# Up-projection chunks of the PEER stage: deeper ring of split weights, earlier row load, reordered GpSimd work

A Trainium2 kernel in raw Bass, reviewed for correctness before it was run.

## The reference

~~~python
import math
import jax, jax.numpy as jnp
from jax import lax
import numpy as np
D_MODEL = 1024
BATCH = 1
SEQ = 1024
DEPTH = 1
ATTN_HEADS = 8
ATTN_HEAD_DIM = 64
ATTN_V_DIM = 2 * ATTN_HEAD_DIM
ROPE_THETA = 500000.0
ROPE_DIM = ATTN_HEAD_DIM // 4
Q_BLOCK = 128
GMLP_WIDTH = D_MODEL
GMLP_GROUPS = 8
GMLP_GROUP_DIM = GMLP_WIDTH // GMLP_GROUPS
GMLP_CHUNK = 128
PEER_HEADS = 8
PEER_KEYS = 128
PEER_EXPERTS = PEER_KEYS * PEER_KEYS
PEER_TOPK = 16
PEER_QDIM = 256
PEER_HALF = PEER_QDIM // 2
PEER_TOKEN_BLOCK = 128
NORM_EPS = 1e-6
N_MOD = 6
Q_COLS = ATTN_HEADS * 2 * ATTN_HEAD_DIM
K_COLS = ATTN_HEADS * 2 * ATTN_HEAD_DIM
V_COLS = ATTN_HEADS * ATTN_V_DIM
Z_COLS = 2 * GMLP_WIDTH
GATE_COLS = 2 * D_MODEL
IN_COLS = Q_COLS + K_COLS + V_COLS + Z_COLS + GATE_COLS
SPLITS = [Q_COLS, Q_COLS + K_COLS, Q_COLS + K_COLS + V_COLS, Q_COLS + K_COLS + V_COLS + Z_COLS]
kernel_name = "hybrid_diffattn_gmlp_peer_encoder"
def rms_norm(x, g):
    xf = x.astype(jnp.float32)
    y = xf * lax.rsqrt(jnp.mean(xf * xf, axis=-1, keepdims=True) + NORM_EPS)
    return (y * g.astype(jnp.float32)).astype(x.dtype)
def layer_norm(x, g, b):
    xf = x.astype(jnp.float32)
    mu = jnp.mean(xf, axis=-1, keepdims=True)
    var = jnp.mean(jnp.square(xf - mu), axis=-1, keepdims=True)
    y = (xf - mu) * lax.rsqrt(var + NORM_EPS)
    return (y * g.astype(jnp.float32) + b.astype(jnp.float32)).astype(x.dtype)
def rope_tables(positions, dtype):
    inv_freq = ROPE_THETA ** (-jnp.arange(0, ROPE_DIM, 2, dtype=jnp.float32) / ROPE_DIM)
    ang = positions.astype(jnp.float32)[..., None] * inv_freq
    return (jnp.cos(ang)[:, :, None, None, :].astype(dtype),
            jnp.sin(ang)[:, :, None, None, :].astype(dtype))
def partial_rope(t, cos, sin):
    half = ROPE_DIM // 2
    r1 = t[..., :half]
    r2 = t[..., half:ROPE_DIM]
    return jnp.concatenate([r1 * cos - r2 * sin, r2 * cos + r1 * sin, t[..., ROPE_DIM:]], axis=-1)
def diff_attention(q, k, v, lam):
    B, S = q.shape[0], q.shape[1]
    nb = S // Q_BLOCK
    scale = ATTN_HEAD_DIM ** -0.5
    qb = (q * scale).reshape(B, nb, Q_BLOCK, ATTN_HEADS, 2, ATTN_HEAD_DIM).transpose(1, 0, 2, 3, 4, 5)
    def block(qi):
        s = jnp.einsum('bqhtd,bkhtd->bhtqk', qi, k).astype(jnp.float32)
        p = jax.nn.softmax(s, axis=-1)
        a = p[:, :, 0] - lam * p[:, :, 1]
        return jnp.einsum('bhqk,bkhe->bqhe', a.astype(v.dtype), v)
    o = lax.map(block, qb)
    return o.transpose(1, 0, 2, 3, 4).reshape(B, S, ATTN_HEADS, ATTN_V_DIM)
def spatial_gating(z, ln_g, ln_b, w_s, b_s):
    u, v = jnp.split(z, 2, axis=-1)
    v = layer_norm(v, ln_g, ln_b)
    B, S = v.shape[0], v.shape[1]
    vc = v.reshape(B, S // GMLP_CHUNK, GMLP_CHUNK, GMLP_GROUPS, GMLP_GROUP_DIM)
    sv = jnp.einsum('gpq,bcqgh->bcpgh', w_s, vc) + b_s.T[None, None, :, :, None]
    return u * sv.reshape(B, S, GMLP_WIDTH)
def peer(h, w_q, sub_keys, exp_u, exp_v):
    B, S, D = h.shape
    q = (h @ w_q).reshape(B, S, PEER_HEADS, 2, PEER_HALF)
    s = jnp.einsum('bshtd,htnd->bshtn', q, sub_keys).astype(jnp.float32)
    s_top, i_top = lax.top_k(s, PEER_TOPK)
    cand = s_top[..., 0, :, None] + s_top[..., 1, None, :]
    cand_idx = i_top[..., 0, :, None] * PEER_KEYS + i_top[..., 1, None, :]
    cand = cand.reshape(B, S, PEER_HEADS, PEER_TOPK * PEER_TOPK)
    cand_idx = cand_idx.reshape(B, S, PEER_HEADS, PEER_TOPK * PEER_TOPK)
    best, sel = lax.top_k(cand, PEER_TOPK)
    idx = jnp.take_along_axis(cand_idx, sel, axis=-1)
    g = jax.nn.softmax(best, axis=-1).astype(h.dtype)
    T = B * S
    E = PEER_HEADS * PEER_TOPK
    nb = T // PEER_TOKEN_BLOCK
    xt = h.reshape(nb, PEER_TOKEN_BLOCK, D)
    it = idx.reshape(nb, PEER_TOKEN_BLOCK, E)
    gt = g.reshape(nb, PEER_TOKEN_BLOCK, E)
    def block(args):
        xb, ib, gb = args
        u = exp_u[ib]
        a = jax.nn.gelu(jnp.einsum('td,ted->te', xb, u)) * gb
        return jnp.einsum('te,ted->td', a, exp_v[ib])
    y = lax.map(block, (xt, it, gt))
    return y.reshape(B, S, D)
def setup_inputs(seed: int = 0) -> dict:
    key = jax.random.key(seed)
    ks = jax.random.split(key, 32)
    f32 = jnp.float32
    L, D = DEPTH, D_MODEL
    def nrm(k, shape, std):
        return jax.random.normal(k, shape, f32) * std
    def gain(k, shape):
        return 1.0 + 0.02 * jax.random.normal(k, shape, f32)
    x = jax.random.normal(ks[0], (BATCH, SEQ, D), f32)
    c = jax.random.normal(ks[1], (BATCH, D), f32)
    offset = jax.random.randint(ks[2], (BATCH, 1), 0, 1024, dtype=jnp.int32)
    positions = jnp.arange(SEQ, dtype=jnp.int32)[None, :] + offset
    return {
        "x": x,
        "c": c,
        "positions": positions,
        "w_ada": nrm(ks[3], (L, D, N_MOD * D), 0.5 * D ** -0.5),
        "b_ada": nrm(ks[4], (L, N_MOD * D), 0.02),
        "g_pre_mix": gain(ks[5], (L, D)),
        "g_post_mix": gain(ks[6], (L, D)),
        "w_in": nrm(ks[7], (L, D, IN_COLS), D ** -0.5),
        "lambda_q1": nrm(ks[8], (L, ATTN_HEAD_DIM), 0.1),
        "lambda_k1": nrm(ks[9], (L, ATTN_HEAD_DIM), 0.1),
        "lambda_q2": nrm(ks[10], (L, ATTN_HEAD_DIM), 0.1),
        "lambda_k2": nrm(ks[11], (L, ATTN_HEAD_DIM), 0.1),
        "g_subln": gain(ks[12], (L, ATTN_V_DIM)),
        "w_attn_branch": nrm(ks[13], (L, V_COLS, D), V_COLS ** -0.5),
        "gmlp_ln_g": gain(ks[14], (L, GMLP_WIDTH)),
        "gmlp_ln_b": nrm(ks[15], (L, GMLP_WIDTH), 0.02),
        "w_spatial": nrm(ks[16], (L, GMLP_GROUPS, GMLP_CHUNK, GMLP_CHUNK), GMLP_CHUNK ** -0.5),
        "b_spatial": gain(ks[17], (L, GMLP_GROUPS, GMLP_CHUNK)),
        "w_gmlp_branch": nrm(ks[18], (L, GMLP_WIDTH, D), GMLP_WIDTH ** -0.5),
        "w_out": nrm(ks[19], (L, D, D), D ** -0.5),
        "g_pre_ffn": gain(ks[20], (L, D)),
        "g_post_ffn": gain(ks[21], (L, D)),
        "w_peer_q": nrm(ks[22], (L, D, PEER_HEADS * PEER_QDIM), D ** -0.5),
        "peer_sub_keys": nrm(ks[23], (L, PEER_HEADS, 2, PEER_KEYS, PEER_HALF), PEER_HALF ** -0.5),
        "peer_u": nrm(ks[24], (L, PEER_EXPERTS, D), D ** -0.5),
        "peer_v": nrm(ks[25], (L, PEER_EXPERTS, D), PEER_HEADS ** -0.5),
    }
def reference(x, c, positions, w_ada, b_ada, g_pre_mix, g_post_mix, w_in,
              lambda_q1, lambda_k1, lambda_q2, lambda_k2, g_subln, w_attn_branch,
              gmlp_ln_g, gmlp_ln_b, w_spatial, b_spatial, w_gmlp_branch, w_out,
              g_pre_ffn, g_post_ffn, w_peer_q, peer_sub_keys, peer_u, peer_v):
    B, S, D = x.shape
    cos, sin = rope_tables(positions, x.dtype)
    c_act = jax.nn.silu(c)
    for l in range(DEPTH):
        mod = c_act @ w_ada[l] + b_ada[l]
        sh1, sc1, gt1, sh2, sc2, gt2 = [m[:, None, :] for m in jnp.split(mod, N_MOD, axis=-1)]
        h = rms_norm(x, g_pre_mix[l]) * (1.0 + sc1) + sh1
        p = h @ w_in[l]
        q, k, v, z, gates = jnp.split(p, SPLITS, axis=-1)
        q = partial_rope(q.reshape(B, S, ATTN_HEADS, 2, ATTN_HEAD_DIM), cos, sin)
        k = partial_rope(k.reshape(B, S, ATTN_HEADS, 2, ATTN_HEAD_DIM), cos, sin)
        v = v.reshape(B, S, ATTN_HEADS, ATTN_V_DIM)
        lambda_init = 0.8 - 0.6 * math.exp(-0.3 * l)
        lam = (jnp.exp(jnp.sum(lambda_q1[l].astype(jnp.float32) * lambda_k1[l].astype(jnp.float32)))
               - jnp.exp(jnp.sum(lambda_q2[l].astype(jnp.float32) * lambda_k2[l].astype(jnp.float32)))
               + lambda_init)
        o = diff_attention(q, k, v, lam)
        o = rms_norm(o, g_subln[l]) * (1.0 - lambda_init)
        y_attn = o.reshape(B, S, V_COLS) @ w_attn_branch[l]
        sg = spatial_gating(jax.nn.gelu(z), gmlp_ln_g[l], gmlp_ln_b[l], w_spatial[l], b_spatial[l])
        y_gmlp = sg @ w_gmlp_branch[l]
        gate_a, gate_g = jnp.split(jax.nn.sigmoid(gates), 2, axis=-1)
        mix = (gate_a * y_attn + gate_g * y_gmlp) @ w_out[l]
        x = x + gt1 * rms_norm(mix, g_post_mix[l])
        h2 = rms_norm(x, g_pre_ffn[l]) * (1.0 + sc2) + sh2
        y = peer(h2, w_peer_q[l], peer_sub_keys[l], peer_u[l], peer_v[l])
        x = x + gt2 * rms_norm(y, g_post_ffn[l])
    return x
_drawn_inputs = setup_inputs
def setup_inputs(seed=0):
    import zlib
    import numpy as np
    out = dict(_drawn_inputs(seed))
    spreads = {}
    factors = {'lambda_k1': 6.761,
     'lambda_q2': 7.069,
     'g_subln': 2.896,
     'gmlp_ln_g': 2.996,
     'gmlp_ln_b': 2.927,
     'b_spatial': 3.056,
     'g_post_ffn': 8.0}
    for name, (base, spread) in spreads.items():
        noise = np.random.default_rng([zlib.crc32(name.encode()), seed]).standard_normal(out[name].shape)
        drawn = base * np.exp(spread * noise) if base else spread * noise
        out[name] = __import__('jax').numpy.asarray(drawn.astype(out[name].dtype))
    for name, factor in factors.items():
        out[name] = (out[name] * factor).astype(out[name].dtype)
    return out
~~~

## The kernel before

This version passed the check below.

Parts that the change does not touch are left out, as marked.

~~~python
import math
from contextlib import ExitStack
import numpy as np
import concourse.bass as bass
from concourse import mybir
F32 = mybir.dt.float32
F32R = mybir.dt.float32r
F16 = mybir.dt.float16
I32 = mybir.dt.int32
U32 = mybir.dt.uint32
ALU = mybir.AluOpType
ACT = mybir.ActivationFunctionType
AXX = mybir.AxisListType.X
P = 128
T = 1024
D = 1024
KT = D // P
TB = T // P
HALF = 512
HEADS = 8
MAP_DIM = 64
TOPK = 16
SIDES = 2 * HEADS
KEYS = 128
NMOD = 6 * KT
EPS = 1e-6
LAMBDA_INIT = 0.8 - 0.6 * math.exp(-0.3 * 0)
SCALE = MAP_DIM ** -0.5
ROPE_DIM = MAP_DIM // 4
ROPE_THETA = 500000.0
LOWEST = -3.0e38
WEIGHT_SCALE = 2.0 ** 14
ND = 4
NG = TB - ND
EARLY_DOTS = 144
Q0, K0, V0, ZU0, ZV0, GA0, GG0 = 0, 8, 16, 24, 32, 40, 48
class Layer:
# ... lines 38 to 41 left out
    def sb(self, ctx, name, shape, dt=F32):
        return ctx.enter_context(self.nc.sbuf_tensor(name, shape, dt))
    def sem(self, name):
        self.stage_sems.append(self.nc.alloc_semaphore(name=name))
# ... lines 46 to 51 left out
    def scratch(self, name, shape):
        return self.nc.dram_tensor(name, shape, F32, kind="Internal").ap()
    def build(self):
        nc = self.nc
        with self.ctx:
# ... lines 57 to 65 left out
            self.psum = c.enter_context(nc.psum_tensor("psum", [P, 8, HALF], F32))
# ... lines 67 to 77 left out
            with ExitStack() as acts:
# ... lines 79 to 105 left out
                lists = [far.enter_context(nc.sbuf_tensor(name, [P, NG, P], dt, side="right"))
                         for name, dt in (("expert_at", U32), ("expert_of", U32), ("weight_of", F32))]
                lists.append(far.enter_context(nc.sbuf_tensor("dots", [P, 2, P], F32, side="right")))
# ... lines 109 to 115 left out
    def conditioning(self, x):
        nc, a = self.nc, self.a
        NBUF = 4
        NOW = 2 * KT
# ... lines 120 to 129 left out
        with ExitStack() as s:
# ... lines 131 to 140 left out
            NSMALL = 9
# ... lines 142 to 473 left out
    def attention(self, h_hi, h_lo):
# ... lines 475 to 480 left out
        KK, QQ, VV = range(3)
        TILE0 = (K0, Q0, V0)
        HALVES = [(i, half) for i in (KK, QQ, VV) for half in range(2)]
        BPH = TB
# ... lines 485 to 504 left out
        with ExitStack() as c:
# ... lines 506 to 544 left out
            PROJECTS = {b: b for b in range(6)}
            PREPARES = {b: b - 1 for b in range(1, 7)}
            SPLITS = {0: (QQ, 0), 2: (VV, 0), 4: (KK, 1)}
            with nc.Block() as block:
# ... lines 549 to 558 left out
                def _(act):
                    def split_weights(g, i):
                        r = g.ring(i)
                        act.wait_ge(w_loaded[r], g.loads(i))
                        act.wait_ge(projected, g.at(6, 2 * i + 2))
                        act.activation(flat(w_hi, r), raw[:], ACT.Copy).then_inc(w_hi_done, 1)
                    def copy(g, e):
                        act.wait_ge(projected, g.at(6, e + 5))
                        act.wait_ge(x_split, g.at(6, e + 5))
                        act.activation(plain[:, e % 2], job, ACT.Copy).then_inc(copied, 1)
                    def high(g, e):
                        i, half = HALVES[e]
                        if i == VV:
                            act.wait_ge(prepared, g.at(6, e + 1))
                            act.activation(v_hi[:, g.par, cols(half)], job, ACT.Copy).then_inc(x_hi_done, 1)
                        else:
                            act.wait_ge(rope, g.at(12, 3 * e + 3))
# ... lines 576 to 589 left out
                    def turned_hi(h, b):
# ... lines 591 to 593 left out
                        act.activation(a_hi[:, :, (b % 4) * P:(b % 4 + 1) * P], turned.rearrange("p (k q) -> p k q", q=P),
                                       ACT.Copy).then_inc(a_hi_done, 1)
                    def out(h, half):
                        act.wait_ge(out_summed, h.at(2, half + 2))
                        act.wait_ge(stored[1 - half], h.at(16, 16 + 16 * half))
                        act.activation(o[:], o_acc, ACT.Copy).then_inc(out_copied, 1)
                        act.wait_ge(out_copied, h.at(2, half + 2))
                        act.dma_start(self.o_scr[bass.ds(h.at(1, 0), 1), :, cols(half)].rearrange("o p n -> (o p) n"),
# ... lines 602 to 638 left out
                def _(dve):
# ... lines 640 to 643 left out
                    def split_weights(g, i):
                        r = g.ring(i)
                        dve.wait_ge(w_hi_done, g.at(3, i + 1))
                        dve.tensor_tensor(flat(w_lo, r), raw[:], flat(w_hi, r).bitcast(F32), ALU.subtract).then_inc(w_split, 1)
                    def swing(g, e):
                        i, half = HALVES[e]
# ... lines 650 to 687 left out
                    def turned_lo(h, b):
                        dve.wait_ge(a_hi_done, h.at(BPH, b + 1))
                        q = slice((b % 4) * P, (b % 4 + 1) * P)
                        dve.tensor_tensor(a_lo[:, :, q], turned.rearrange("p (k q) -> p k q", q=P),
                                          a_hi[:, :, q].bitcast(F32), ALU.subtract).then_inc(a_split, 1)
                    def body(h, g):
                        for b in range(BPH):
# ... lines 695 to 812 left out
    def gmlp_and_gates(self, h_hi, h_lo):
        nc, a, ps = self.nc, self.a, self.psum
        GATES = 2 * KT
        TILES = 2 * KT + GATES
        MADE = NMOD - 2 * GATES
# ... lines 818 to 825 left out
        with ExitStack() as c:
# ... lines 827 to 893 left out
            with nc.Block() as block:
# ... lines 895 to 900 left out
                def _(dve):
                    dve.wait_ge(mean_done, 1)
                    for k in range(KT):
                        dve.tensor_tensor(zv[:, k], zv[:, k], ps[:, 0:2].rearrange("p b t -> p (b t)"), ALU.subtract).then_inc(centred, 1)
                    dve.wait_ge(dotted, GATES + 2)
                    dve.tensor_tensor(self.mod[:, MADE:NMOD], self.mod[:, MADE:NMOD], self.b_ada[:, MADE:NMOD], ALU.add).then_inc(chain, 1)
                    dve.wait_ge(chain, 2)
                    K = KT
# ... lines 909 to 916 left out
    def spatial(self, zv, rstd, w, bias, tables):
        nc, a, ps = self.nc, self.a, self.psum
        G = KT
# ... lines 920 to 936 left out
        with ExitStack() as c:
# ... lines 938 to 944 left out
            with nc.Block() as block:
# ... lines 946 to 967 left out
                def _(act):
                    act.wait_ge(tables, 32)
                    act.activation(w_hi[:], w[:], ACT.Copy).then_inc(w_hi_done, 1)
                    def affine(j, s):
                        act.wait_ge(normed, j + 1)
                        act.activation(v[:, s], v[:, s], ACT.Identity, bias=ln_b[:, bass.ds(j, 1)], scale=ln_g[:, bass.ds(j, 1)]).then_inc(affined, 1)
                    def high(j, s):
                        act.wait_ge(v_turned, j + 1)
                        act.wait_ge(mixed, j + 1)
                        act.activation(v_hi[:, s], turned[s], ACT.Copy).then_inc(v_hi_done, 1)
                    affine(0, 0)
                    affine(1, 1)
# ... lines 980 to 986 left out
                def _(dve):
                    dve.sem_inc(gated, 2)
                    dve.sem_inc(biased, 2)
                    dve.wait_ge(w_hi_done, 1)
                    dve.tensor_tensor(w_lo[:], w[:], w_hi[:].bitcast(F32), ALU.subtract).then_inc(w_split, 1)
                    def norm(j, s):
                        dve.tensor_tensor(v[:, s], zv[:, bass.ds(j, 1)].rearrange("p o t -> p (o t)"), rstd[:], ALU.mult).then_inc(normed, 1)
                    def low(j, s):
                        dve.wait_ge(v_hi_done, j + 1)
                        dve.tensor_tensor(v_lo[:, s], turned[s], v_hi[:, s].bitcast(F32), ALU.subtract).then_inc(v_split, 1)
                    def finish(j, s):
                        dve.wait_ge(mixed, j + 3)
# ... lines 999 to 1051 left out
    def head_norm(self, o, hi, lo):
# ... lines 1053 to 1064 left out
        with ExitStack() as c:
            sq = self.sb(c, "head_sq", [P, 2, T])
            token = self.sb(c, "head_token", [P, HEADS * TB])
            with nc.Block() as block:
# ... lines 1069 to 1073 left out
                def _(act):
# ... lines 1075 to 1081 left out
                    for h in range(HEADS):
                        act.wait_ge(normed, h + 1)
                        act.activation(hi[:, h], o[:, h], ACT.Copy).then_inc(hi_done, 1)
                @block.tensor
                def _(pe):
# ... lines 1087 to 1095 left out
                def _(dve):
# ... lines 1097 to 1107 left out
                    for h in range(HEADS):
# ... lines 1109 to 1114 left out
                        dve.wait_ge(hi_done, h + 1)
                        dve.tensor_tensor(lo[:, h], o[:, h], hi[:, h].bitcast(F32), ALU.subtract).then_inc(lo_done, 1)
    def load_gates(self, gate, first, g_loaded, also=lambda pool, it, s: None):
        def program(pool, emptied):
# ... lines 1119 to 1125 left out
    def attention_branch(self, wide, x_hi, x_lo, sg_hi, sg_lo):
# ... lines 1127 to 1132 left out
        with ExitStack() as c:
            gate = self.sb(c, "attn_gate", [P, 2, T])
            raw = self.sb(c, "attn_sg_raw", [P, 2, T])
            def act_out(act, j, s, acc, emptied):
                act.wait_ge(sg_loaded[s], j * 8 + (16 - 8 * s))
                act.activation(column(sg_hi, j), raw[:, s], ACT.Copy).then_inc(sg_hi_done, 1)
            def dve_out(dve, j, s, acc, emptied):
                dve.wait_ge(g_loaded[s], j * 8 + (16 - 8 * s))
                dve.tensor_tensor(column(wide, j), acc, gate[:, s], ALU.mult).then_inc(emptied, 1)
                dve.wait_ge(sg_hi_done, j + 1)
                dve.tensor_tensor(column(sg_lo, j), raw[:, s], column(sg_hi, j).bitcast(F32), ALU.subtract).then_inc(sg_split, 1)
            def load_sg(pool, it, s):
                pool.wait_ge(sg_split, it * 2 + (s + 1))
# ... lines 1146 to 1153 left out
    def spatial_branch(self, wide, x_hi, x_lo, m_hi, m_lo):
# ... lines 1155 to 1159 left out
        with ExitStack() as c:
            gate = self.sb(c, "spat_gate", [P, 2, T])
            term = self.sb(c, "spat_term", [P, 2, T])
            def act_out(act, j, s, acc, emptied):
                act.wait_ge(added, j + 1)
                act.activation(column(m_hi, j), column(wide, j), ACT.Copy).then_inc(m_hi_done, 1)
            def dve_out(dve, j, s, acc, emptied):
                dve.wait_ge(g_loaded[s], j * 8 + (16 - 8 * s))
# ... lines 1168 to 1170 left out
                dve.wait_ge(m_hi_done, j + 1)
                dve.tensor_tensor(column(m_lo, j), column(wide, j), column(m_hi, j).bitcast(F32), ALU.subtract).then_inc(m_split, 1)
            self.projection("spat", self.a["w_gmlp"], 0, x_hi, x_lo, KT, act_out=act_out, dve_out=dve_out,
                            pool_program=self.load_gates(gate, KT, g_loaded))
    def out_projection(self, wide, m_hi, m_lo, total):
        squared = self.sem("out_squared")
        summed = self.sem("out_summed")
        with ExitStack() as c:
            sq = self.sb(c, "out_sq", [P, 2, T])
            def act_out(act, j, s, acc, emptied):
                act.wait_ge(summed, j + 1)
                act.activation(sq[:, s], acc, ACT.Square).then_inc(squared, 1)
                act.activation(wide[:, bass.ds(j, 1)].rearrange("p o t -> p (o t)"), acc, ACT.Copy).then_inc(emptied, 1)
            def dve_out(dve, j, s, acc, emptied):
                dve.wait_ge(squared, j + 1)
# ... lines 1186 to 1240 left out
    def finish(self, wide):
        with ExitStack() as c:
            x1 = self.sb(c, "x_out", [P, KT, T])
            self.add_normed("final", wide, self.coef[:, 3 * KT:4 * KT], self.x1_scr.rearrange("k p t -> p k t"), x1,
                            self.a["out"].rearrange("(k p) t -> p k t", p=P))
    def route(self, h2_hi, h2_lo, lists):
        with ExitStack() as c:
            vals = self.sb(c, "top_vals", [P, TB, SIDES, TOPK])
# ... lines 1249 to 1254 left out
            self.stage_end()
    def token_rows(self, h2_hi, h2_lo):
        nc, ps = self.nc, self.psum
        turned = self.sem("rows_turned")
        copied = self.sem("rows_copied")
        stored = [self.sem(f"rows_stored{s}") for s in range(2)]
        with ExitStack() as c:
            rows = self.sb(c, "h2_rows", [P, 2, D])
            to = [ps[:, 2 * s:2 * s + 2].rearrange("p b t -> p (b t)") for s in range(2)]
            with nc.Block() as block:
# ... lines 1265 to 1276 left out
                def _(act):
                    for g in range(NG):
                        act.wait_ge(turned, g + 1)
                        if g >= 2:
                            act.wait_ge(stored[g % 2], 16 * (g // 2))
                        act.activation(rows[:, g % 2], to[g % 2], ACT.Copy).then_inc(copied, 1)
                        act.wait_ge(copied, g + 1)
                        act.dma_start(self.h2_scr[g], rows[:, g % 2]).then_inc(stored[g % 2], 16)
                    for s in range(2):
                        act.wait_ge(stored[s], 16 * (NG // 2))
    def side_tops(self, h2_hi, h2_lo, vals, idxs):
# ... lines 1288 to 1296 left out
        NTOPS = 5 * TB + 2
        with ExitStack() as c:
# ... lines 1299 to 1301 left out
            with nc.Block() as block:
# ... lines 1303 to 1306 left out
                def _(act):
                    act.wait_ge(keys_loaded, 16)
                    act.activation(k_hi[:], k_raw[:], ACT.Copy).then_inc(keys_hi_done, 1)
                @block.vector
                def _(dve):
                    dve.wait_ge(keys_hi_done, 1)
                    dve.tensor_tensor(k_lo[:], k_raw[:], k_hi[:].bitcast(F32), ALU.subtract).then_inc(keys_split, 1)
            q_hi = self.sb(c, "rq_hi_t", [P, 2, T], F32R)
            q_lo = self.sb(c, "rq_lo_t", [P, 2, T], F32R)
# ... lines 1316 to 1319 left out
            def act_out(act, j, s, acc, emptied):
                act.wait_ge(scored, j + 1)
                act.activation(q_hi[:, s], acc, ACT.Copy).then_inc(q_hi_done, 1)
            def dve_out(dve, j, s, acc, emptied):
                dve.wait_ge(q_hi_done, j + 1)
                dve.tensor_tensor(q_lo[:, s], acc, q_hi[:, s].bitcast(F32), ALU.subtract).then_inc(emptied, 1)
            def top(dve, j, s):
                n = [0]
# ... lines 1328 to 1370 left out
    def up_and_lists(self, vals, idxs, h2_hi, h2_lo, expert_at, expert_of, weight_of, dots):
        nc, a, ps = self.nc, self.a, self.psum
        SEL = HEADS * TOPK
        GROUP, QUAD = 8, 4
        PIECES = 8
        GROUPS = P // GROUP
        QUADS = P // QUAD
        PER_BLOCK = 20
        AHEAD = 6
        UNITS = KT * (PER_BLOCK - AHEAD) // GROUPS
        C = KEYS
        LATE = ND * PER_BLOCK
# ... lines 1383 to 1385 left out
        chosen = self.sem("sc_chosen")
        turned = self.sem("sc_turned")
        listed = self.sem("sc_listed")
        onehots = self.sem("sc_onehots")
        keys_ready = self.sem("sc_keys_ready")
        distances = self.sem("sc_distances")
        matrices = self.sem("sc_matrices")
        staged = self.sem("sc_staged")
        stored = self.sem("sc_stored")
        iotas = self.sem("sc_iotas")
        u_loaded = [self.sem(f"sc_u_loaded{s}") for s in range(2)]
        u_hi_done = self.sem("sc_u_hi")
        u_split = self.sem("sc_u_split")
        hidden = self.sem("sc_hidden")
        gelu_done = self.sem("sc_gelu")
        h_stored = [self.sem(f"sc_h_stored{s}") for s in range(2)]
        hid = [ps[:, s] for s in range(2)]
        U_RING = 4
        TAIL = C - LATE
        PER_CHUNK = EARLY_DOTS // TAIL
        EXP_AT, CHOSEN_AT, TURN_AT, LIST_AT = 4, 9, 11, 14
        rows_loaded = [self.sem(f"sc_rows_loaded{s}") for s in range(2)]
        u_got = [self.sem(f"sc_u_got{r}") for r in range(U_RING)]
        dotted = self.sem("sc_dotted")
        u_hi = [h2_hi[:, 2 * s:2 * s + 2, HALF:T] for s in range(2)]
        u_lo = [h2_lo[:, 2 * s:2 * s + 2, HALF:T] for s in range(2)]
        with ExitStack() as c:
            cand = self.sb(c, "sc_cand", [P, HEADS, TOPK, TOPK])
            cand2 = self.sb(c, "sc_cand2", [P, HEADS, TOPK * TOPK])
            best = self.sb(c, "sc_best", [P, HEADS, TOPK])
            pos = self.sb(c, "sc_pos", [P, HEADS, TOPK], U32)
            pos_i = self.sb(c, "sc_pos_i", [P, 2, SEL], U32)
            pos_h = self.sb(c, "sc_pos_h", [P, 2, SEL], F16)
            norm = self.sb(c, "sc_norm", [P, 2, HEADS])
            picks = self.sb(c, "sc_picks", [P, 3, SEL])
            scaled = self.sb(c, "sc_scaled", [SEL, P])
            key_pair = self.sb(c, "sc_key_pair", [SEL, 2, P])
            weight_h = self.sb(c, "sc_weight_h", [SEL, P], F16)
            parts = self.sb(c, "sc_weight_parts", [SEL, 2, P])
            iota16 = self.sb(c, "sc_iota16", [P, TOPK], F16)
            key_of = self.sb(c, "sc_key_of", [SEL, KEYS], F16)
            second = self.sb(c, "sc_second", [SEL, 2, GROUP, KEYS], F16)
            away = self.sb(c, "sc_away", [SEL, 2, GROUP, KEYS], F16)
            w_hi = self.sb(c, "sc_w_hi", [SEL, 2, GROUP, KEYS], F16)
            w_lo = self.sb(c, "sc_w_lo", [SEL, 2, GROUP, KEYS], F16)
            stage = self.sb(c, "sc_stage", [P, KEYS, P])
            u_raw = self.sb(c, "sc_u_raw", [P, 2, D])
            gelu = self.sb(c, "sc_gelu_t", [P, 2, HALF])
            rows = [w[:].rearrange("k s g n -> k (s g n)").bitcast(F32) for w in (away, second)]
            flat_cand = (cand[:].rearrange("p h a b -> p (h a b)"), cand2[:].rearrange("p h c -> p (h c)"))
            u_rows = [flat_cand[r // 2][:, r % 2 * D:(r % 2 + 1) * D] for r in range(U_RING)]
            with nc.Block() as block:
                @block.sync
                def _(sp):
                    dst = self.route_scr.rearrange("i j (b t) -> b j i t", t=P)
                    def load(j):
                        if j >= C:
                            return
                        if j >= 2:
                            sp.wait_ge(u_split, j - 1)
                        sp.dma_start(u_raw[:, j % 2], a["peer_uT"][j]).then_inc(u_loaded[j % 2], 16)
                    def store(b, piece):
                        k = slice(piece * KEYS // PIECES, (piece + 1) * KEYS // PIECES)
                        sp.dma_start(dst[b, :, k], stage[:, k]).then_inc(stored, 16)
                    load(0)
                    load(1)
                    for b in range(ND + 1):
                        if b:
                            sp.wait_ge(staged, QUADS * b)
                        if b == ND:
                            for g in range(2):
                                sp.dma_start(rows[g], self.h2_scr[g]).then_inc(rows_loaded[g], 16)
                        for i in range(PER_BLOCK):
                            if b and i < PIECES:
                                store(b - 1, i)
                            load(b * PER_BLOCK + 2 + i)
                    for j in range((ND + 1) * PER_BLOCK + 2, C):
                        load(j)
                    sp.wait_ge(stored, 16 * PIECES * ND)
                    for s in range(2):
                        sp.wait_ge(h_stored[s], 16 * (C // 2))
                @block.gpsimd
                def _(pool):
                    pool.iota(iota16[:], [[1, TOPK]], base=0, channel_multiplier=0, allow_small_or_imprecise_dtypes=True).then_inc(iotas, 1)
                    pool.iota(key_of[:], [[1, KEYS]], base=0, channel_multiplier=0, allow_small_or_imprecise_dtypes=True).then_inc(iotas, 1)
                    every_u = self.u_rows.rearrange("i j d -> (i j) d")
                    def fetch_u(n):
                        r = n % U_RING
                        if n >= U_RING:
                            pool.wait_ge(dotted, n - U_RING + 1)
                        pool.indirect_dma_start(u_rows[r], None, every_u,
                                                bass.IndirectOffsetOnAxis(ap=expert_at[:, n // P, n % P:n % P + 1], axis=0)).then_inc(u_got[r], 16)
                    for j in range(C):
                        s = j % 2
                        if j >= LATE:
                            if j == LATE:
                                pool.wait_ge(listed, NG)
                            for i in range(PER_CHUNK):
                                fetch_u((j - LATE) * PER_CHUNK + i)
                        pool.wait_ge(u_hi_done, j + 1)
                        pool.tensor_tensor(u_lo[s], u_raw[:, s].rearrange("p (h n) -> p h n", h=2), u_hi[s].bitcast(F32), ALU.subtract).then_inc(u_split, 1)
                @block.vector
                def _(dve):
                    n = [0]
                    def do(ins):
                        n[0] += 1
                        ins.then_inc(chain, 1)
                    def all_so_far():
                        if n[0]:
                            dve.wait_ge(chain, n[0])
                    def routing(n, part):
                        b = n // 2 if n % 2 == 0 else ND + n // 2
                        g = b - ND
                        shape = [P, HEADS, TOPK, TOPK]
                        val = vals[:, b].rearrange("p (h s) k -> p h s k", s=2)
                        idx = idxs[:, b].rearrange("p (h s) k -> p h s k", s=2)
                        cflat = [cand[:, h].rearrange("p a b -> p (a b)") for h in range(HEADS)]
                        weight = picks[:, 2].rearrange("p (h k) -> p h k", k=TOPK)
                        half = lambda w: w.bitcast(F16)[:, 0:SEL * TOPK]
                        eq_flat = half(cand2[:].rearrange("p h c -> p (h c)"))
                        prod_flat = half(cand[:].rearrange("p h k a -> p (h k a)"))
                        eq = eq_flat.rearrange("p (k a) -> p k a", a=TOPK)
                        eq4 = eq_flat.rearrange("p (h k a) -> p h k a", h=HEADS, a=TOPK)
                        prod = prod_flat.rearrange("p (k a) -> p k a", a=TOPK)
                        prod4 = prod_flat.rearrange("p (h k a) -> p h k a", h=HEADS, a=TOPK)
# ... lines 1511 to 1529 left out
                        elif part == 3:
# ... lines 1531 to 1533 left out
                            if n:
                                dve.wait_ge(turned, n)
                            dve.tensor_tensor(weight, best[:], best[:, :, 0:1].to_broadcast([P, HEADS, TOPK]), ALU.subtract).then_inc(exp_in, 1)
                        elif part == 4:
                            for h in range(HEADS):
# ... lines 1539 to 1572 left out
                    def tables(b):
# ... lines 1574 to 1583 left out
                        for q in range(GROUPS):
                            s = q % 2
                            if b or q >= 2:
                                dve.wait_ge(onehots, b * GROUPS + q - 1)
                                dve.wait_ge(matrices, b * QUADS + 2 * q - 2)
                            for i in range(GROUP):
# ... lines 1590 to 1592 left out
                                dve.tensor_scalar(w_lo[:, s, i], key_of[:], at_first, parts[:, 1, t:t + 1], ALU.is_equal, ALU.mult)
                            dve.wait_ge(distances, b * GROUPS + q + 1)
                            dve.tensor_scalar(second[:, s].rearrange("k g n -> k (g n)"), away[:, s].rearrange("k g n -> k (g n)"),
                                              0.0, None, ALU.is_equal).then_inc(onehots, 1)
                            routing(2 * b + 1, q)
                        dve.wait_ge(onehots, (b + 1) * GROUPS)
                    def dot(n):
                        r, g = n % U_RING, n // P
                        if n % P == 0:
                            dve.wait_ge(rows_loaded[g], 16)
                        dve.wait_ge(u_got[r], 16 * (n // U_RING + 1))
                        dve.tensor_tensor_reduce(out=u_rows[r], in0=u_rows[r], in1=rows[g], scale=1.0, scalar=0.0,
                                                 op0=ALU.mult, op1=ALU.add, accum_out=dots[:, g, n % P:n % P + 1]).then_inc(dotted, 1)
                    dve.wait_ge(iotas, 2)
                    for b in range(ND):
                        for part in range(CHOSEN_AT + 1):
                            routing(2 * b, part)
                        tables(b)
                    dve.wait_ge(listed, NG)
                    for n in range(EARLY_DOTS):
                        dot(n)
                    dve.wait_ge(dotted, EARLY_DOTS)
                @block.scalar
                def _(act):
                    def split(j):
                        s = j % 2
                        act.wait_ge(u_loaded[s], 16 * (j // 2 + 1))
                        act.activation(u_hi[s], u_raw[:, s].rearrange("p (h n) -> p h n", h=2), ACT.Copy).then_inc(u_hi_done, 1)
                    def chunk(j):
                        s = j % 2
                        act.wait_ge(hidden, j + 1)
                        if j >= 2:
                            act.wait_ge(h_stored[s], 16 * (j // 2))
                        act.activation(gelu[:, s], hid[s], ACT.Gelu_apprx_tanh).then_inc(gelu_done, 1)
                        act.wait_ge(gelu_done, j + 1)
                        act.dma_start(self.h_scr[j], gelu[:, s]).then_inc(h_stored[s], 16)
                        if j + 2 < C:
                            split(j + 2)
                    split(0)
                    split(1)
                    weight = picks[:, 2]
                    def exponentials(n):
                        act.wait_ge(exp_in, n + 1)
                        act.activation(weight, weight, ACT.Exp).then_inc(exp_out, 1)
                    def apart(b, q):
                        s = q % 2
                        if b or q >= 2:
                            act.wait_ge(onehots, b * GROUPS + q - 1)
                        for i in range(GROUP):
                            t = q * GROUP + i
                            last = act.activation(away[:, s, i], key_of[:], ACT.Abs, bias=key_pair[:, 1, t:t + 1], scale=-1.0)
                        last.then_inc(distances, 1)
                    for b in range(ND):
                        j = b * PER_BLOCK
                        chunk(j)
                        chunk(j + 1)
                        exponentials(2 * b)
                        for i in range(2, AHEAD):
                            chunk(j + i)
                        act.wait_ge(keys_ready, b + 1)
                        apart(b, 0)
                        apart(b, 1)
                        if b:
                            act.wait_ge(stored, 16 * PIECES * b)
                        made = AHEAD
                        for q in range(GROUPS):
                            for quad in (2 * q, 2 * q + 1):
                                act.wait_ge(matrices, b * QUADS + quad + 1)
                                act.activation(stage[:, :, quad * QUAD:(quad + 1) * QUAD].rearrange("j i t -> j t i"),
                                               ps[:, 4 + quad % 4].rearrange("j (t i) -> j t i", i=KEYS), ACT.Copy).then_inc(staged, 1)
                            if q + 2 < GROUPS:
                                apart(b, q + 2)
                            if q == EXP_AT:
                                exponentials(2 * b + 1)
                            if UNITS * (q + 1) >= KT * (made + 1 - AHEAD):
                                chunk(j + made)
                                made += 1
                        assert made == PER_BLOCK
                    for j in range(LATE, C):
                        chunk(j)
                @block.tensor
                def _(pe):
                    def piece(j, k):
                        s = j % 2
                        if k == 0:
                            pe.wait_ge(u_split, j + 1)
                            if j >= 2:
                                pe.wait_ge(gelu_done, j - 1)
                        part, cols = k // 4, slice((k % 4) * P, (k % 4 + 1) * P)
                        last = self.product3(pe, hid[s], u_hi[s][:, part, cols], u_lo[s][:, part, cols], h2_hi[:, k, 0:HALF], h2_lo[:, k, 0:HALF],
                                             k == 0, k == KT - 1)
                        if k == KT - 1:
                            last.then_inc(hidden, 1)
                    for b in range(ND):
                        for i in range(AHEAD):
                            for k in range(KT):
                                piece(b * PER_BLOCK + i, k)
                        pe.wait_ge(chosen, 2 * b + 1)
                        if b:
                            pe.wait_ge(staged, b * QUADS)
                        for i in range(3):
                            last = pe.transpose(ps[:, 4, i * P:(i + 1) * P], picks[:, i], self.ident[:])
                        last.then_inc(turned, 1)
                        for q in range(GROUPS):
                            for unit in range(UNITS * q, UNITS * (q + 1)):
                                piece(b * PER_BLOCK + AHEAD + unit // KT, unit % KT)
                            pe.wait_ge(onehots, b * GROUPS + q + 1)
                            s = q % 2
                            for half in range(2):
                                quad = 2 * q + half
                                if quad < 4:
                                    pe.wait_ge(keys_ready, b + 1)
                                if b or quad >= 4:
                                    pe.wait_ge(staged, b * QUADS + quad - 3)
# ... lines 1707 to 1720 left out
    def experts(self, y, expert_at, expert_of, weight_of, dots):
        nc, a, ps = self.nc, self.a, self.psum
        C = KEYS
        SEG = C // NG
        DOTS = P // SEG
        DOT_CHUNKS = (NG * P - EARLY_DOTS) // DOTS
        LANES = 4
        U_RING, V_RING = 4, 2
# ... lines 1729 to 1751 left out
        with ExitStack() as c:
# ... lines 1753 to 1769 left out
            with nc.Block() as block:
                @block.sync
                def _(sp):
                    for g2 in range(1, 3):
                        sp.dma_start(rows[:, g2 % 2], self.h2_scr[g2]).then_inc(rows_loaded[g2 % 2], 16)
                    for j in range(C):
                        s = j % 2
                        if j == SEG:
                            sp.wait_ge(dotted, 2 * P - EARLY_DOTS)
                            sp.dma_start(rows[:, 1], self.h2_scr[3]).then_inc(rows_loaded[1], 16)
                        if j >= 2:
                            sp.wait_ge(a_split, j - 1)
# ... lines 1782 to 1810 left out
                def _(act):
                    def parts(j):
# ... lines 1813 to 1815 left out
                        act.wait_ge(weighted, j + 1)
                        act.activation(act_hi[:, ring], g[:, s], ACT.Copy).then_inc(a_hi_done, 1)
                        act.wait_ge(v_loaded[s], 16 * (j // 2 + 1))
                        act.activation(v_hi[:, ring], v_raw[:, s], ACT.Copy).then_inc(v_hi_done, 1)
                    def row_out(b):
                        act.wait_ge(mixed, 32 * (b + 1))
                        act.activation(row[:], row_ps, ACT.Copy).then_inc(row_copied, 1)
                    def place_row(b):
                        act.wait_ge(row_turned, b + 1)
                        tok = slice(HALF + b * P, HALF + (b + 1) * P)
                        act.activation(y[:, :, tok], turn_ps.rearrange("p (k t) -> p k t", t=P), ACT.Copy).then_inc(row_placed, 1)
                    def gates_curve(b):
                        if b:
                            act.wait_ge(dotted, P * (b + 1) - EARLY_DOTS)
                        act.activation(curve[:], dots[:, b % 2], ACT.Gelu_apprx_tanh).then_inc(curved, 1)
                    def gates_in(b):
# ... lines 1832 to 1835 left out
                        act.activation(spread[:, on:on + 32 * P].rearrange("p (t w) -> p t w", w=32)[:, :, 0:1].rearrange("p t w -> p (t w)"),
                                       gate_t, ACT.Copy).then_inc(spaced, 1)
                        if b:
                            place_row(b - 1)
# ... lines 1840 to 1848 left out
                def _(dve):
                    dve.memset(spread[:], 0.0).then_inc(zeroed, 1)
                    def dot(n):
                        r, b, i = n % U_RING, n // P, n - EARLY_DOTS
                        if i == 0 or n % P == 0:
                            dve.wait_ge(rows_loaded[b % 2], 16 * (b // 3 + 1))
                        dve.wait_ge(u_got[r], 16 * (i // U_RING + 1))
                        dve.tensor_tensor_reduce(out=u_rows[:, r], in0=u_rows[:, r], in1=rows[:, b % 2], scale=1.0, scalar=0.0,
# ... lines 1857 to 1865 left out
                    for j in range(C):
# ... lines 1867 to 1869 left out
                        if j == 0:
                            dve.memset(y[:, :, 0:HALF], 0.0).then_inc(zeroed, 1)
                        dve.wait_ge(g_loaded[s], 16 * (j // 2 + 1))
                        dve.wait_ge(h_loaded[s], 16 * (j // 2 + 1))
# ... lines 1874 to 1882 left out
                        dve.wait_ge(a_hi_done, j + 1)
                        dve.tensor_tensor(act_lo[:, ring], g[:, s], act_hi[:, ring].bitcast(F32), ALU.subtract).then_inc(a_split, 1)
                        if j >= 2:
                            add(j // 2 - 1, tiles[1:2])
                        dve.wait_ge(v_hi_done, j + 1)
                        dve.tensor_tensor(v_lo[:, ring], v_raw[:, s], v_hi[:, ring].bitcast(F32), ALU.subtract).then_inc(v_split, 1)
                        for n in next_dots[1:2]:
                            dot(n)
# ... lines 1891 to 1952 left out
def kernel(**inputs):
# ... lines 1954 to 1991 left out
    aps = {k.removesuffix("_dram"): nc.dram_tensor(k, v.shape, mybir.dt.from_np(v.dtype), kind="ExternalInput").ap() for k, v in arrays.items()}
    aps["out"] = nc.dram_tensor("out", (D, T), F32, kind="ExternalOutput").ap()
# ... lines 1994 to 1997 left out
~~~

## The change

The split up-projection weights get four ring slots instead of two, taking the whole unused upper token half of `h2_hi` and `h2_lo`, so that ScalarE and GpSimd can prepare weights four chunks ahead of TensorE. In the late chunks GpSimd now splits a chunk before it queues that chunk's expert gathers, so the matmuls do not wait behind gather back-pressure. The first block of token rows is loaded once the last one-hot table has been made, without waiting for the last staged copy, so the early dot products can begin sooner.

~~~diff
--- before.py
+++ after.py
@@ -1406,10 +1406,11 @@
         EXP_AT, CHOSEN_AT, TURN_AT, LIST_AT = 4, 9, 11, 14
         rows_loaded = [self.sem(f"sc_rows_loaded{s}") for s in range(2)]
         u_got = [self.sem(f"sc_u_got{r}") for r in range(U_RING)]
         dotted = self.sem("sc_dotted")
-        u_hi = [h2_hi[:, 2 * s:2 * s + 2, HALF:T] for s in range(2)]
-        u_lo = [h2_lo[:, 2 * s:2 * s + 2, HALF:T] for s in range(2)]
+        SPLITS = 4
+        u_hi = [h2_hi[:, 2 * r:2 * r + 2, HALF:T] for r in range(SPLITS)]
+        u_lo = [h2_lo[:, 2 * r:2 * r + 2, HALF:T] for r in range(SPLITS)]
         with ExitStack() as c:
             cand = self.sb(c, "sc_cand", [P, HEADS, TOPK, TOPK])
             cand2 = self.sb(c, "sc_cand2", [P, HEADS, TOPK * TOPK])
             best = self.sb(c, "sc_best", [P, HEADS, TOPK])
@@ -1449,13 +1450,15 @@
                         sp.dma_start(dst[b, :, k], stage[:, k]).then_inc(stored, 16)
                     load(0)
                     load(1)
                     for b in range(ND + 1):
+                        if b == ND:
+                            sp.wait_ge(onehots, ND * GROUPS)
+                            sp.dma_start(rows[0], self.h2_scr[0]).then_inc(rows_loaded[0], 16)
                         if b:
                             sp.wait_ge(staged, QUADS * b)
                         if b == ND:
-                            for g in range(2):
-                                sp.dma_start(rows[g], self.h2_scr[g]).then_inc(rows_loaded[g], 16)
+                            sp.dma_start(rows[1], self.h2_scr[1]).then_inc(rows_loaded[1], 16)
                         for i in range(PER_BLOCK):
                             if b and i < PIECES:
                                 store(b - 1, i)
                             load(b * PER_BLOCK + 2 + i)
@@ -1475,16 +1478,16 @@
                             pool.wait_ge(dotted, n - U_RING + 1)
                         pool.indirect_dma_start(u_rows[r], None, every_u,
                                                 bass.IndirectOffsetOnAxis(ap=expert_at[:, n // P, n % P:n % P + 1], axis=0)).then_inc(u_got[r], 16)
                     for j in range(C):
-                        s = j % 2
+                        s, r = j % 2, j % SPLITS
+                        pool.wait_ge(u_hi_done, j + 1)
+                        pool.tensor_tensor(u_lo[r], u_raw[:, s].rearrange("p (h n) -> p h n", h=2), u_hi[r].bitcast(F32), ALU.subtract).then_inc(u_split, 1)
                         if j >= LATE:
                             if j == LATE:
                                 pool.wait_ge(listed, NG)
                             for i in range(PER_CHUNK):
                                 fetch_u((j - LATE) * PER_CHUNK + i)
-                        pool.wait_ge(u_hi_done, j + 1)
-                        pool.tensor_tensor(u_lo[s], u_raw[:, s].rearrange("p (h n) -> p h n", h=2), u_hi[s].bitcast(F32), ALU.subtract).then_inc(u_split, 1)
                 @block.vector
                 def _(dve):
                     n = [0]
                     def do(ins):
@@ -1616,21 +1619,21 @@
                 def _(act):
                     def split(j):
                         s = j % 2
                         act.wait_ge(u_loaded[s], 16 * (j // 2 + 1))
-                        act.activation(u_hi[s], u_raw[:, s].rearrange("p (h n) -> p h n", h=2), ACT.Copy).then_inc(u_hi_done, 1)
+                        act.activation(u_hi[j % SPLITS], u_raw[:, s].rearrange("p (h n) -> p h n", h=2), ACT.Copy).then_inc(u_hi_done, 1)
                     def chunk(j):
                         s = j % 2
                         act.wait_ge(hidden, j + 1)
                         if j >= 2:
                             act.wait_ge(h_stored[s], 16 * (j // 2))
                         act.activation(gelu[:, s], hid[s], ACT.Gelu_apprx_tanh).then_inc(gelu_done, 1)
                         act.wait_ge(gelu_done, j + 1)
                         act.dma_start(self.h_scr[j], gelu[:, s]).then_inc(h_stored[s], 16)
-                        if j + 2 < C:
-                            split(j + 2)
-                    split(0)
-                    split(1)
+                        if j + SPLITS < C:
+                            split(j + SPLITS)
+                    for j in range(SPLITS):
+                        split(j)
                     weight = picks[:, 2]
                     def exponentials(n):
                         act.wait_ge(exp_in, n + 1)
                         act.activation(weight, weight, ACT.Exp).then_inc(exp_out, 1)
@@ -1672,15 +1675,15 @@
                         chunk(j)
                 @block.tensor
                 def _(pe):
                     def piece(j, k):
-                        s = j % 2
+                        s, r = j % 2, j % SPLITS
                         if k == 0:
                             pe.wait_ge(u_split, j + 1)
                             if j >= 2:
                                 pe.wait_ge(gelu_done, j - 1)
                         part, cols = k // 4, slice((k % 4) * P, (k % 4 + 1) * P)
-                        last = self.product3(pe, hid[s], u_hi[s][:, part, cols], u_lo[s][:, part, cols], h2_hi[:, k, 0:HALF], h2_lo[:, k, 0:HALF],
+                        last = self.product3(pe, hid[s], u_hi[r][:, part, cols], u_lo[r][:, part, cols], h2_hi[:, k, 0:HALF], h2_lo[:, k, 0:HALF],
                                              k == 0, k == KT - 1)
                         if k == KT - 1:
                             last.then_inc(hidden, 1)
                     for b in range(ND):
~~~

## The check

The check is the build for the chip, then a run in the instruction-level simulator with its race detector on. The run must end, and the outputs must be finite and agree with the reference within bounds. The ways it can end:

A. it passes
B. a data race: two accesses to the same memory (SBUF, PSUM or DRAM) that nothing orders, a PSUM bank conflict among them
C. a semaphore race: a wait that different increments can meet, or an increment or clear that is not ordered with a wait and can change what the wait sees
D. deadlock or hang: instructions wait on each other for ever, whether the build finds the cycle, the simulator stops, or the run times out
E. NaN or inf turns up in an output or on the way
F. wrong values: finite, but they differ from the reference by more than the check allows
G. a read of memory that was never written or still holds another tile's data, or an access out of bounds
H. the build refuses the kernel: no space, an operand or instruction that the hardware rules do not allow, or a check of the builder such as low-precision accumulation
I. the chip stops the program with an error

## The review, before the run

**Ring storage.** `u_hi[r]` is `h2_hi[:, 2 * r:2 * r + 2, HALF:T]` for r = 0..3. That covers k = 0..7 of the upper token half and stays in bounds. TensorE reads `h2_hi[:, k, 0:HALF]`, so ring and operand are disjoint. The upper-half tokens were already copied to `h2_scr` in `token_rows`, an earlier block. No visible line uses k = 4..7 of that half.

**Ring reuse.** `split(j + SPLITS)` follows `act.wait_ge(hidden, j + 1)`, so TensorE has finished with slot j%4 before ScalarE rewrites it. GpSimd writes `u_lo[r]` after `u_hi_done >= j + 1`, which inherits that order. ScalarE, GpSimd and TensorE all index with j % 4. Safe.

**`u_raw`, still two slots.** `load(j)` waits for `u_split >= j - 1`, so GpSimd has finished with chunk j-2. GpSimd itself waited for ScalarE's copy. Safe. Each `u_loaded[s]` has only one load in flight.

**Row load.** `rows[0]` is `away`. ScalarE writes it, and DVE reads it in the `is_equal` that increments `onehots`. `onehots >= ND * GROUPS` = 64 means the last read is over. `rows[1]` is `second`, which TensorE reads, and it still waits for `staged` at 128. Both are 4096 bytes per partition. Safe.

**GpSimd order.** The split of chunk 80 now precedes the wait on `listed`. TensorE's block 3 needs only splits through chunk 79, so this order is no worse.

**Prefetch distance against the SP program (least trust).** ScalarE now asks for chunk j+4 at the end of `chunk(j)`, but SP's schedule still has a lead of two. In SP's trip b = 0, `load(b * PER_BLOCK + 2 + i)` issues loads 2..21. Load 22 belongs to trip b = 1 and sits behind `sp.wait_ge(staged, QUADS * b)`, which is `staged >= 32`.

ScalarE makes `staged`, two per q, and interleaves chunks through `if UNITS * (q + 1) >= KT * (made + 1 - AHEAD)`. UNITS is 7 and KT is 8. `made` starts at 6, and the test holds at q = 1..7 (chunks 6..12) and q = 9..15 (chunks 13..19). At q = 14 it reads 105 >= 104, so `chunk(18)` runs there.

- At that point `staged` is 30, because quads 30 and 31 belong to q = 15.
- `chunk(18)` calls `split(22)`, which waits for `u_loaded[0] >= 16 * 12 = 192`.
- The even loads issued so far are 0, 2, ..., 20. That is eleven loads, or 176.
- The twelfth is load 22, which SP issues only after `staged >= 32`.
- ScalarE runs in order and cannot reach the last two staged copies until `split(22)` returns.

ScalarE waits for SP and SP waits for ScalarE. No visible line increments `staged` or `u_loaded` from anywhere else. The other engines then run dry. GpSimd waits for `u_hi_done >= 23`, TensorE stops at `piece(21, 0)` on `gelu_done >= 20`, and DVE stops for the next exponentials.

Before the change, block 0's last request was `split(21)` after `chunk(19)`, and load 21 is exactly the last load of trip 0. `split(22)` came after `chunk(20)`, when all 32 staged copies were already issued. The old lead of two matched the `+ 2` in SP's loop.

**Start-up.** Splits 0..3 run in front of everything. Load 2 needs `u_split >= 1` and load 3 needs 2. GpSimd supplies both after ScalarE's first two copies, so there is no stall.

**Numerics, shapes and dtypes.** The same three-product scheme, shapes and casts are used, so there is nothing new here.

Chances: A 4, B 2, C 1, D 90, E 0, F 1, G 1, H 1, I 0.

Forecast: D

## The result

The version deadlocked.

~~~text
DeadlockException: Deadlock detected!
simulate(): machine quiescent with 63 timeline(s) still parked — deadlock:
  core 0 I-10308: parked on SemWait { wait: SyncWait { sync_type: semaphore, id: 102, ant_name: Some("sc_exp_out"), wait_mode: sem_ge_imm, wait_value: Some(3), wait_reg: None }, receive_overhead_ns: 7 }
  core 0 I-10310: parked on DeviceAcquire { device: Engine { engine: DVE, component: WAIT_STAGE }, role: OTHER, parts: DeviceParts { mask: 65535, mode: 0 } }
  core 0 I-10312: parked on DeviceAcquire { device: Engine { engine: DVE, component: WAIT_STAGE }, role: OTHER, parts: DeviceParts { mask: 65535, mode: 0 } }
  core 0 I-10314: parked on DeviceAcquire { device: Engine { engine: DVE, component: WAIT_STAGE }, role: OTHER, parts: DeviceParts { mask: 65535, mode: 0 } }
  core 0 I-10315: parked on DeviceAcquire { device: Engine { engine: DVE, component: WAIT_STAGE }, role: OTHER, parts: DeviceParts { mask: 65535, mode: 0 } }
  core 0 I-10317: parked on DeviceAcquire { device: Engine { engine: DVE, component: WAIT_STAGE }, role: OTHER, parts: DeviceParts { mask: 65535, mode: 0 } }
  core 0 I-10319: parked on DeviceAcquire { device: Engine { engine: DVE, component: WAIT_STAGE }, role: OTHER, parts: DeviceParts { mask: 65535, mode: 0 } }
  core 0 I-10320: parked on DeviceAcquire { device: Engine { engine: DVE, component: WAIT_STAGE }, role: OTHER, parts: DeviceParts { mask: 65535, mode: 0 } }
  core 0 I-10323: parked on DeviceAcquire { device: Engine { engine: DVE, component: WAIT_STAGE }, role: OTHER, parts: DeviceParts { mask: 65535, mode: 0 } }
  core 0 I-12348: parked on SemWait { wait: SyncWait { sync_type: semaphore, id: 113, ant_name: Some("sc_u_loaded0"), wait_mode: sem_ge_imm, wait_value: Some(192), wait_reg: None }, receive_overhead_ns: 8 }
  core 0 I-12350: parked on DeviceAcquire { device: Engine { engine: Activation, component: WAIT_STAGE }, role: OTHER, parts: DeviceParts { mask: 65535, mode: 0 } }
  core 0 I-12352: parked on DeviceAcquire { device: Engine { engine: Activation, component: WAIT_STAGE }, role: OTHER, parts: DeviceParts { mask: 65535, mode: 0 } }
  core 0 I-12354: parked on DeviceAcquire { device: Engine { engine: Activation, component: WAIT_STAGE }, role: OTHER, parts: DeviceParts { mask: 65535, mode: 0 } }
  core 0 I-14608: parked on DeviceAcquire { device: Engine { engine: PE, component: WAIT_STAGE }, role: OTHER, parts: DeviceParts { mask: 65535, mode: 0 } }
[cut]
~~~

## The repair

A later version passed the same check. Against the failing version:

~~~diff
--- before.py
+++ after.py
@@ -1442,33 +1442,35 @@
                     def load(j):
                         if j >= C:
                             return
                         if j >= 2:
                             sp.wait_ge(u_split, j - 1)
                         sp.dma_start(u_raw[:, j % 2], a["peer_uT"][j]).then_inc(u_loaded[j % 2], 16)
                     def store(b, piece):
                         k = slice(piece * KEYS // PIECES, (piece + 1) * KEYS // PIECES)
                         sp.dma_start(dst[b, :, k], stage[:, k]).then_inc(stored, 16)
-                    load(0)
-                    load(1)
+                    FIRST = 2 + SPLITS
+                    for j in range(FIRST):
+                        load(j)
                     for b in range(ND + 1):
                         if b == ND:
                             sp.wait_ge(onehots, ND * GROUPS)
                             sp.dma_start(rows[0], self.h2_scr[0]).then_inc(rows_loaded[0], 16)
                         if b:
                             sp.wait_ge(staged, QUADS * b)
                         if b == ND:
                             sp.dma_start(rows[1], self.h2_scr[1]).then_inc(rows_loaded[1], 16)
                         for i in range(PER_BLOCK):
-                            if b and i < PIECES:
-                                store(b - 1, i)
-                            load(b * PER_BLOCK + 2 + i)
-                    for j in range((ND + 1) * PER_BLOCK + 2, C):
+                            if b and i < PIECES // 2:
+                                store(b - 1, 2 * i)
+                                store(b - 1, 2 * i + 1)
+                            load(b * PER_BLOCK + FIRST + i)
+                    for j in range((ND + 1) * PER_BLOCK + FIRST, C):
                         load(j)
                     sp.wait_ge(stored, 16 * PIECES * ND)
                     for s in range(2):
                         sp.wait_ge(h_stored[s], 16 * (C // 2))
                 @block.gpsimd
                 def _(pool):
                     pool.iota(iota16[:], [[1, TOPK]], base=0, channel_multiplier=0, allow_small_or_imprecise_dtypes=True).then_inc(iotas, 1)
                     pool.iota(key_of[:], [[1, KEYS]], base=0, channel_multiplier=0, allow_small_or_imprecise_dtypes=True).then_inc(iotas, 1)
                     every_u = self.u_rows.rearrange("i j d -> (i j) d")
@@ -1476,23 +1478,25 @@
                         r = n % U_RING
                         if n >= U_RING:
                             pool.wait_ge(dotted, n - U_RING + 1)
                         pool.indirect_dma_start(u_rows[r], None, every_u,
                                                 bass.IndirectOffsetOnAxis(ap=expert_at[:, n // P, n % P:n % P + 1], axis=0)).then_inc(u_got[r], 16)
                     for j in range(C):
                         s, r = j % 2, j % SPLITS
                         pool.wait_ge(u_hi_done, j + 1)
                         pool.tensor_tensor(u_lo[r], u_raw[:, s].rearrange("p (h n) -> p h n", h=2), u_hi[r].bitcast(F32), ALU.subtract).then_inc(u_split, 1)
-                        if j >= LATE:
-                            if j == LATE:
+                        if j >= LATE + SPLITS - 1:
+                            if j == LATE + SPLITS - 1:
                                 pool.wait_ge(listed, NG)
                             for i in range(PER_CHUNK):
-                                fetch_u((j - LATE) * PER_CHUNK + i)
+                                fetch_u((j - LATE - SPLITS + 1) * PER_CHUNK + i)
+                    for n in range(EARLY_DOTS - (SPLITS - 1) * PER_CHUNK, EARLY_DOTS):
+                        fetch_u(n)
                 @block.vector
                 def _(dve):
                     n = [0]
                     def do(ins):
                         n[0] += 1
                         ins.then_inc(chain, 1)
                     def all_so_far():
                         if n[0]:
                             dve.wait_ge(chain, n[0])
~~~

## Which parts matter

Each of these was run through the same check:

- only the part of the repair at lines 1451 to 1452 (from `load(0)`) of the failing version: failed with a data race ("RaceCondition: Single-core race (core 0) / WRITE(sc_u_raw) without proper synchronization with prior op WRITE(sc_u_raw) that updates sc_u_loaded0 to 48, but this WRITE only waited on sc_u_loaded0 >= 32 since its last clear or decrement (533 increments before that are not counted). Both are SDMA packets (numbered per (queue, engine) ring, over the whole run, in the order their producers registered them): prior is packets on HWDGE queue of SP (qSPDynamicHW) engines 0,1,2,3,4,5,6,7,8,9,10,11,12,13,14,15 (#283 on engine 0); current is packets on HWDGE queue ")
- only the part of the repair at lines 1485 to 1489 (from `if j >= LATE:`) of the failing version: deadlocked, as before
- the repair without its part at lines 1462 to 1465 (from `if b and i < PIECES:`) of the failing version: failed with a data race ("RaceCondition: Single-core race (core 0) / WRITE(sc_u_raw) without proper synchronization with prior op WRITE(sc_u_raw) that updates sc_u_loaded0 to 48, but this WRITE only waited on sc_u_loaded0 >= 32 since its last clear or decrement (533 increments before that are not counted). Both are SDMA packets (numbered per (queue, engine) ring, over the whole run, in the order their producers registered them): prior is packets on HWDGE queue of SP (qSPDynamicHW) engines 0,1,2,3,4,5,6,7,8,9,10,11,12,13,14,15 (#283 on engine 0); current is packets on HWDGE queue ")
- the repair without its part at lines 1485 to 1489 (from `if j >= LATE:`) of the failing version: deadlocked, as before

## Why

**The fault.** ScalarE's split distance was raised from two to four by `if j + SPLITS < C:` and `split(j + SPLITS)`. SP's program kept its lead of two in `load(b * PER_BLOCK + 2 + i)`.

Code order on SP: trip b = 0 issues loads 2 to 21. Trip b = 1 opens with `sp.wait_ge(staged, QUADS * b)`, which is `staged >= 32`, and only then issues load 22.

Code order on ScalarE in block 0: each q makes two staged copies, then perhaps runs `chunk(j + made)`. At q = 14 the test reads 7 * 15 = 105 >= 8 * 13 = 104, so `chunk(18)` runs. It ends in `split(22)`. The last two staged copies come after it, at q = 15.

`split(22)` waits for `u_loaded[0] >= 16 * 12 = 192`. Loads 0, 2, ..., 20 are eleven, so the semaphore stands at 176. ScalarE waits for load 22, SP holds that load behind `staged >= 32`, and `staged` can only reach 30.

**The message.** `sc_u_loaded0` with wait value 192 is this wait. DVE's `sc_exp_out` at 3 follows: the third increment is `exponentials(2)`, which ScalarE reaches in block 1, behind the stall. The PE line shows no semaphore, and the printed lines stop before any SP wait, so those ends are read from code.

**What the repair does.** `FIRST = 2 + SPLITS`, the prologue loop and `load(b * PER_BLOCK + FIRST + i)` carry trip 0 up to load 25. Load 22 then no longer stands behind `staged`. This cures the cycle.

The prologue and the loop index are one change. Both runs that had the prologue without the loop index ran into the `sc_u_raw` race: loads 0 to 5 are issued, then trip 0 issues load 2 again. The loop index without the prologue was not run; by the code, loads 2 to 5 would then be missing. By then SP has waited for `u_split >= 4`, which implies `sc_u_loaded0 >= 32`, while load 4 takes it to 48. That matches the race text, and it comes from dividing the repair, not from the failing version.

**The other two parts.** These serve the longer lead.

- GpSimd: without this part the repair deadlocked, so it is needed with a lead of six. By the code, trip b = 3 now ends with load 85, which needs `u_split >= 84`. GpSimd in the failing order splits chunk 81, then stops in `fetch_u(4)` on `dotted >= 1`. DVE's `dot(0)` waits for `rows_loaded[0]`, which SP issues after load 85. Load 84 needs `u_split >= 83`, and GpSimd has given 82. Starting the gathers at `LATE + SPLITS - 1` puts split 83 ahead of them. Alone, this part deadlocked too, as the first cycle remains.
- Paired stores: with one store per trip, `store(0, 7)` would follow load 32, which needs split 30, issued after `chunk(26)`. ScalarE waits for all eight stores before that chunk. Two per trip put the last store ahead of load 29. No run isolates this, since the store lines were only removed together with the load index.

**Not involved.** The four-slot ring indices, the early load of `rows[0]` and the two-slot `u_raw` stay unchanged in the passing version.

**Not settled.** The text of the second deadlock is not printed, so its cycle is a reading of the code. Whether a lead of four, with stores and gathers left alone, would pass was not run. By the same counts it issues load 23 before `staged >= 32` and load 83 with `u_split >= 82`, so it may be enough.

## On a chip

The kernel would hang on a chip as well, since SP and ScalarE each hold an in-order instruction stream and neither wait can ever be met. This rests on the code's order, and on the Trainium skill's page "Debugging Trainium Hangs", which names an unsatisfiable set of semaphore waits as a cause of kernel hangs.

## The review in hindsight

The review was right, down to the wait value. The deciding step was to put SP's and ScalarE's programs side by side in code order at the block boundary: "`chunk(18)` calls `split(22)`, which waits for `u_loaded[0] >= 16 * 12 = 192`", against a load held behind `staged >= 32` with only 30 copies made. It evaluated the test on `UNITS` for each q instead of assuming that the chunk fell after the last copy. It also checked that the old distance just fitted, with load 21 the last of trip 0.

Its predicted stop for DVE, "the next exponentials", agrees with the printed wait on `sc_exp_out`. Its finding that the GpSimd order is no worse concerns the failing version, and no run contradicts it: the deadlock without the GpSimd part arose once SP's lead had become six.

## What to carry to other kernels

When a consumer's prefetch distance grows, find the program that issues the loads and compare its lead with the new distance, above all where that program stops on another semaphore between two loads. Work out the trip in which the first extra request falls, and ask whether the requester must still produce what the loader is waiting for. Lengthening the loader's lead moves its other waits too: here the longer lead also needed a later start of the gathers, without which the kernel deadlocked again. A prologue and the loop index that continues it must change together: lengthening the prologue alone issued loads twice, as the race in the partial runs shows.
